# A change to a kernel

A Trainium2 kernel in Tile. Each change is traced through the code before it is run; then its result is given, and at the end why.

## The inputs

From the reference program:

~~~python
D_MODEL = 1024
BATCH = 1
SEQ = 256
DEPTH = 2
GRID_W = 64
CTX_LEN = 256
FOURIER_WIDTH = 256
FOURIER_GROUPS = 4
FOURIER_GROUP_DIM = FOURIER_WIDTH // FOURIER_GROUPS
ATTN_WIDTH = D_MODEL - FOURIER_WIDTH
DIFF_HEAD_DIM = 64
DIFF_HEADS = ATTN_WIDTH // (2 * DIFF_HEAD_DIM)
DIFF_SUBHEADS = 2 * DIFF_HEADS
DIFF_V_DIM = 2 * DIFF_HEAD_DIM
MIX_WIDTH = FOURIER_WIDTH + ATTN_WIDTH
IN_WIDTH = FOURIER_WIDTH + 3 * ATTN_WIDTH
Q_OFF = FOURIER_WIDTH
K_OFF = FOURIER_WIDTH + ATTN_WIDTH
V_OFF = FOURIER_WIDTH + 2 * ATTN_WIDTH
Q_BLOCK = 128
ROPE_BASE = 10000.0
ROPE_AXIS_DIM = DIFF_HEAD_DIM // 2
N_EXPERTS = 16
N_GROUPS = 4
EXPERTS_PER_GROUP = N_EXPERTS // N_GROUPS
TOP_K = 2
D_EXPERT = D_MODEL // 2
ALPHA = (2 * DEPTH) ** 0.25
BETA = (8 * DEPTH) ** -0.25
LN_EPS = 1e-5
kernel_name = "hybrid_fourier_diffattn_grouped_moe_dit"
_drawn_inputs = setup_inputs
def setup_inputs(seed: int = 0) -> dict:
    key = jax.random.key(seed)
    ks = jax.random.split(key, 20)
    def n(k, shape, s):
        return jax.random.normal(k, shape, jnp.float32) * s
    C = FOURIER_GROUP_DIM
    return {
        "x": n(ks[0], (BATCH, SEQ, D_MODEL), 1.0),
        "c": n(ks[1], (BATCH, D_MODEL), 1.0),
        "ctx": n(ks[2], (BATCH, CTX_LEN, D_MODEL), 1.0),
        "c_ctx": n(ks[3], (D_MODEL,), 1.0),
        "w_mod": n(ks[4], (DEPTH, D_MODEL, 6 * D_MODEL), D_MODEL ** -0.5),
        "b_mod": n(ks[5], (DEPTH, 6 * D_MODEL), 0.02),
        "w_in": n(ks[6], (DEPTH, D_MODEL, IN_WIDTH), D_MODEL ** -0.5),
        "w_fourier": n(ks[7], (DEPTH, FOURIER_GROUPS, C, C), C ** -0.5),
        "lam_qk": n(ks[8], (DEPTH, 4, DIFF_HEAD_DIM), 0.1),
        "subln_g": 1.0 + n(ks[9], (DEPTH, DIFF_V_DIM), 0.02),
        "w_out": n(ks[10], (DEPTH, MIX_WIDTH, D_MODEL), MIX_WIDTH ** -0.5 * BETA),
        "ln_attn_g": 1.0 + n(ks[11], (DEPTH, D_MODEL), 0.02),
        "ln_attn_b": n(ks[12], (DEPTH, D_MODEL), 0.02),
        "ln_ffn_g": 1.0 + n(ks[13], (DEPTH, D_MODEL), 0.02),
        "ln_ffn_b": n(ks[14], (DEPTH, D_MODEL), 0.02),
        "w_router": n(ks[15], (D_MODEL, N_EXPERTS), D_MODEL ** -0.5),
        "router_bias": n(ks[16], (N_EXPERTS,), 0.01),
        "w_gate": n(ks[17], (DEPTH, N_EXPERTS, D_MODEL, D_EXPERT), D_MODEL ** -0.5),
        "w_up": n(ks[18], (DEPTH, N_EXPERTS, D_MODEL, D_EXPERT), D_MODEL ** -0.5),
        "w_down": n(ks[19], (DEPTH, N_EXPERTS, D_EXPERT, D_MODEL), D_EXPERT ** -0.5 * BETA),
    }
def setup_inputs(seed=0):
    import zlib
    import numpy as np
    out = dict(_drawn_inputs(seed))
    spreads = {}
    factors = {'lam_qk': 3.328, 'subln_g': 5.919}
    for name, (base, spread) in spreads.items():
        noise = np.random.default_rng([zlib.crc32(name.encode()), seed]).standard_normal(out[name].shape)
        drawn = base * np.exp(spread * noise) if base else spread * noise
        out[name] = __import__('jax').numpy.asarray(drawn.astype(out[name].dtype))
    for name, factor in factors.items():
        out[name] = (out[name] * factor).astype(out[name].dtype)
    return out
~~~

## The kernel

This version passes the check below. Parts that the changes do not touch are left out, as marked.

~~~python
import math
from contextlib import ExitStack
import numpy as np
import concourse.bacc as bacc
import concourse.bass as bass
import concourse.tile as tile
from concourse import mybir
from concourse._compat import with_exitstack
from concourse.bass_utils import run_bass_kernel_spmd
F32 = mybir.dt.float32
F32R = mybir.dt.float32r
BF16 = mybir.dt.bfloat16
I32 = mybir.dt.int32
AF = mybir.ActivationFunctionType
ALU = mybir.AluOpType
AX = mybir.AxisListType.X
P = 128
D = 1024
SEQ = 256
CTX = 256
DEPTH = 2
HEADS = 6
HD = 64
AW = 768
FW = 256
INW = FW + 3 * AW
NE = 16
KS = [3, 5]
# ... lines 29 to 37 stand in the diff
FE = 512
ALPHA = (2 * DEPTH) ** 0.25
EPS = 1e-5
BIG = float(1 << 20)
NEG = -3.0e38
SWAP = [(i + 16) % 32 for i in range(32)]
@with_exitstack
def tile_dit(ctx: ExitStack, tc: tile.TileContext, a: dict, out: bass.AP):
    nc = tc.nc
    big = ctx.enter_context(tc.tile_pool(name="big", bufs=1))
    cst = ctx.enter_context(tc.tile_pool(name="cst", bufs=1))
    wp = ctx.enter_context(tc.tile_pool(name="wp", bufs=3))
    t2p = ctx.enter_context(tc.tile_pool(name="t2p", bufs=6))
    sm = ctx.enter_context(tc.tile_pool(name="sm", bufs=2))
    ps = ctx.enter_context(tc.tile_pool(name="ps", bufs=2, space=bass.MemoryType.PSUM))
    def slot(tag, name, shape=None, dt=F32):
        return big.tile(shape or [P, 4096], dt, name=name, tag=tag)
    def t2(name, shape=None, dt=F32):
        return t2p.tile(shape or [P, 512], dt, name=name, tag="t2")
    def pm(name):
        return ps.tile([P, 2, 512], F32, name=name, tag="m")
    def pt(name, shape=None):
        return ps.tile(shape or [P, 4, P], F32, name=name, tag="t")
    def py(name, shape=None):
        return ps.tile(shape or [P, 512], F32, name=name, tag="y")
    V, S, G, T = nc.vector, nc.scalar, nc.gpsimd, nc.tensor
    ident = cst.tile([P, P], F32, name="ident")
    nc.sync.dma_start(ident, a["c_ident"])
    cin = t2("cin", [8, 2, P])
    nc.sync.dma_start(cin[:, 0], a["c"].rearrange("o (j p) -> (o j) p", p=P))
    nc.sync.dma_start(cin[:, 1], a["c_ctx"].rearrange("(j p) -> j p", p=P))
    xres = slot("X", "xres", [P, 4, D])
    def load_x(t):
        src = a["ctx"] if t < 2 else a["x"]
        nc.sync.dma_start(xres[:, t], src[0, (t % 2) * P:(t % 2 + 1) * P, :])
# ... lines 73 to 76 left out
    cps = pt("cps")
    for s in range(2):
        T.transpose(cps[:, s, 0:8], cin[:, s], ident[0:8, 0:8])
    S.activation(cs[:, :, 1], cps[:, 0, 0:8], AF.Silu)
    S.activation(cs[:, :, 0], cps[:, 1, 0:8], AF.Silu)
    mrow = [tc.dram_tile([2, 6 * D], F32, name=f"mrow{l}") for l in range(DEPTH)]
# ... lines 83 to 101 left out
    def load_mod(l, q, i, tag, after=None):
        src = a["w_mod"][l, :, 2048 * q:2048 * (q + 1)].rearrange("(j p) n -> p j n", p=P)[:, 2 * i:2 * i + 2, :]
        if isinstance(tag, list):
            ws = [slot(k, f"wm{l}{q}{i}{k}", [P, 2048]) for k in tag]
            for jj, w in enumerate(ws):
# ... lines 107 to 118 left out
    def mod_tiles(l, q, tags):
        def bias():
            bt = t2(f"bt{l}{q}")
# ... lines 122 to 130 left out
        acc = (py if l else pt)(f"mod{l}{q}", [P, 512])
        for i in range(4):
            w = wmod.pop((l, q, i)) if (l, q, i) in wmod else load_mod(l, q, i, tags[i % len(tags)])
            for jj in range(2):
                j = 2 * i + jj
                for g in range(4):
                    mm_ = T.matmul(acc[32 * g:32 * g + 32, :], cs[:, j, :], w[jj][:, 512 * g:512 * g + 512],
                                   start=j == 0, stop=j == 7, tile_position=(0, 32 * g)).ins
                    if late and not first:
                        first.append(mm_)
                        behind(mm_, lnm[1], True)
# ... lines 142 to 145 left out
        ev = t2(f"ev{l}{q}")
        V.tensor_tensor(ev, acc, bt, op=ALU.add)
        if q == 2:
            V.tensor_scalar(ev[0:64], ev[0:64], 1.0, None, op0=ALU.add)
        if q == 0:
            tp = pt(f"modtp{l}")
            for c in range(4):
                T.transpose(tp[:, c], ev[:, c * P:(c + 1) * P], ident)
# ... lines 154 to 156 left out
        else:
            for s in range(2):
                nc.scalar.dma_start(
                    mrow[l][s, 2048 * q:2048 * (q + 1)].rearrange("(g n) -> g n", n=512), ev[s:128:32, :])
# ... lines 161 to 163 left out
    iq = ident.rearrange("p (v q r) -> p v q r", v=2, q=2)
# ... lines 165 to 171 left out
    def first_bias(hf):
        bt = t2(f"btf{hf}")
# ... lines 174 to 178 left out
    def first_half(hf, ws, bt):
        acc = pt(f"modf{hf}", [P, 512])
        for i in range(2):
            for jj in range(0, 4, 2):
                for v in range(2):
                    for odd in range(2):
                        r = 32 * (2 * v + odd)
                        j = 4 * i + jj + odd
                        T.matmul(acc[r:r + 32, :], cs[:, j, :], ws[i][:, jj + odd, v],
                                 start=j < 2, stop=j > 5, tile_position=(0, r))
            yield
        ev = t2(f"evf{hf}")
        V.tensor_tensor(ev, acc, bt, op=ALU.add)
        tp = pt(f"modtpf{hf}", [P, 4, 4])
# ... lines 193 to 197 left out
    def run_all(g):
        for _ in g:
            pass
    def bcast_rows(dst, src):
        for k in range(dst.shape[1]):
            nc.scalar.dma_start(dst[:, k], src[k:k + 1].to_broadcast([P, src.shape[1]]))
    def spread_rows(dst, src):
        nc.scalar.dma_start(dst[0:1], src.unsqueeze(0))
# ... lines 206 to 210 left out
    LO, HI = slice(0, SPL), slice(SPL, D)
    def cut(n):
        return slice(0, n), slice(n, D)
# ... lines 214 to 222 left out
    def ln_stats(src, nm, eng=V):
# ... lines 224 to 230 left out
        if eng is G:
# ... lines 232 to 237 left out
        return S.activation(dst, src, AF.Identity, bias=mv[:, 3:4], scale=mv[:, 2:3]).ins
    def split(raw, nm, place=None):
        if place is None:
            wh = wp.tile([P] + list(raw.shape[1:]), F32R, name="wh" + nm, tag="wh")
            wl = wp.tile([P] + list(raw.shape[1:]), F32R, name="wl" + nm, tag="wl")
        else:
            wh, wl = (place[:, v].rearrange("p (j n) -> p j n", j=raw.shape[1]) for v in range(2))
        S.activation(wh, raw, AF.Copy)
        V.tensor_tensor(wl, raw, wh.bitcast(F32), op=ALU.subtract)
        return wh, wl
    def mm3(o, xh, xl, wh, wl, start, stop):
        T.matmul(o, xh, wh, start=start, stop=False)
        T.matmul(o, xl, wh, start=False, stop=False)
        return T.matmul(o, xh, wl, start=False, stop=stop).ins
# ... lines 252 to 254 left out
    nall = [z[:, t] for z in (slot(k, "n" + k, [P, 2, D]) for k in ("QA", "QB")) for t in range(2)]
# ... lines 256 to 265 left out
    for t in range(4):
        mv = ln_stats(xres[:, t], f"a0{t}")
        ln_apply(nall[t], xres[:, t], mv)
        for hf in range(2):
            tp = pt(f"ntp0{t}{hf}")
            for c in range(4):
                j = 4 * hf + c
                T.transpose(tp[:, c], nall[t][:, j * P:(j + 1) * P], ident)
            if hf:
                V.tensor_copy(nT[:, 4 * hf:4 * hf + 4, t * P:(t + 1) * P], tp)
            else:
                S.activation(nT[:, 4 * hf:4 * hf + 4, t * P:(t + 1) * P], tp, AF.Copy)
# ... lines 278 to 289 left out
    nc.sync.dma_start(rbias, a["router_bias"].rearrange("(o e) -> o e", o=1).to_broadcast([P, NE]))
    rt0 = t2("rt0", [P, 2, P])
# ... lines 292 to 298 left out
    iota1 = cst.tile([P, P], BF16, name="iota1")
    G.tensor_copy(iota1, rt0[:, 1])
    info = cst.tile([P, KS[0] + 2, 4, 6], BF16, name="info")
    for c in range(2):
        G.tensor_copy(info[:, :, :, 3 * c], rtab[:, 32:33].unsqueeze(2).to_broadcast([P, KS[0] + 2, 4]))
        G.tensor_copy(info[:, :, :, 3 * c + 1], rtab[:, 40:44].unsqueeze(1).to_broadcast([P, KS[0] + 2, 4]))
# ... lines 305 to 309 left out
    held, copy, one, expert = rtab[:, 72:74], rtab[:, 74:75], rtab[:, 75:76], rtab[:, 76:77]
    steps64, copies = rtab[:, 80:88], rtab[:, 88:96]
    scal = []
    def head_scalars():
        for l in range(DEPTH):
            lam_init = 0.8 - 0.6 * math.exp(-0.3 * l)
            lqt = t2(f"lqt{l}", [P, 4, HD])
            nc.sync.dma_start(lqt, a["lam_qk"][l:l + 1].to_broadcast([P, 4, HD]))
            lpr = t2(f"lpr{l}", [P, 2, HD])
# ... lines 319 to 327 left out
    def attention_phase(l, combine=None, rtags=None):
# ... lines 329 to 333 left out
        def act_first(jq):
            js = slice(2 * jq, 2 * jq + 2)
# ... lines 336 to 343 left out
            S.activation(hh_[:, js], nT[:, js], AF.Copy)
# ... lines 345 to 347 left out
        def act_tile(t):
            s = t // 2
            comb = combine(t)
            while True:
                with ExitStack() as st:
                    for ins in lead if t < 2 else ():
                        st.enter_context(tc.issue_after(ins))
                    if next(comb, 0) == 0:
                        break
                yield
            mv = ln_stats(xres[:, t], f"a{l}{t}")
            n = xres[:, t] if t < 2 else wp.tile([P, D], F32, name=f"n{l}{t}", tag="wl")
            ln_apply(n, xres[:, t], mv)
# ... lines 361 to 363 left out
            for hf in range(2):
                tp = pt(f"ntp{l}{t}{hf}")
                for c in range(4):
                    j = 4 * hf + c
                    turned[0] = T.transpose(tp[:, c], n[:, j * P:(j + 1) * P], ident).ins
                full = t2(f"nf{l}{t}{hf}", [P, 4, P])
                for c in range(4):
                    j = 4 * hf + c
                    if hf or t != 2:
                        S.activation(full[:, c], tp[:, c], AF.Identity, scale=modT[l][:, 1, j, s:s + 1],
                                     bias=modT[l][:, 0, j, s:s + 1])
                    else:
                        V.tensor_scalar(full[:, c], tp[:, c], modT[l][:, 1, j, s:s + 1],
# ... lines 377 to 379 left out
                c1 = S.activation(dh, full, AF.Copy).ins
                c2 = V.tensor_tensor(dl, full, dh.bitcast(F32), op=ALU.subtract).ins
# ... lines 382 to 389 left out
        else:
# ... lines 391 to 399 left out
            for _ in zip(*first):
# ... lines 401 to 420 left out
        def rope(dst, lat, nm):
            w = t2("rp" + nm, [P, 2, SEQ])
# ... lines 423 to 444 left out
        def proj(ti):
# ... lines 446 to 451 left out
            while len(banks) < min(4, len(jobs)):
                m = pm(f"pj{l}{ti}{len(banks)}")
                banks += [m[:, 0], m[:, 1]]
            while len(banks) < len(jobs):
                banks.append(py(f"pjy{l}{ti}{len(banks)}"))
            for jq in range(4):
                wh, wl = split(w[:, 2 * jq:2 * jq + 2], f"i{l}{ti}{jq}")
                for bi, (kind, c, nn, ix) in enumerate(jobs):
                    o = banks[bi]
                    for jj in range(2):
                        j = 2 * jq + jj
                        st, sp = j == 0, j == 7
                        cc = slice(c - c0, c - c0 + nn)
                        if kind in "uv":
                            tk = slice(ix * P, ix * P + P)
                            mm3(o[:, 0:nn], hh_[:, j, tk], hl_[:, j, tk], wh[:, jj, cc], wl[:, jj, cc], st, sp)
                        else:
                            tk = slice(256, 512) if (last and kind == "q") else slice(0, 512)
                            turned[0] = mm3(o[:, tk], wh[:, jj, cc], wl[:, jj, cc], hh_[:, j, tk], hl_[:, j, tk],
# ... lines 471 to 481 left out
            for bi, (kind, c, nn, ix) in enumerate(jobs):
# ... lines 483 to 549 left out
        for _ in mods:
# ... lines 551 to 557 left out
                wraw[i] = wp.tile([P, 2, 512], F32, name=f"wor{l}{i}", tag="wl")
# ... lines 559 to 630 left out
        def weighted(t, h, e, mx, ob, ssq):
# ... lines 632 to 636 left out
            at = t2("at" + nm, [P, 4, P])
# ... lines 638 to 662 left out
        NT = len(lt)
# ... lines 664 to 685 left out
        def out_tile(t):
            fast = t == order[-1]
            dst = otb[fast]
            yp = [py(f"yo{l}{t}{b}") for b in range(2)]
# ... lines 690 to 733 left out
            n = wp.tile([P, D], F32, name=f"h2{l}{t}", tag="wl")
# ... lines 735 to 745 left out
                hp = wp.tile([P, D], F32, name=f"hp{l}{t}", tag="wl")
# ... lines 747 to 856 left out
        V.tensor_tensor(sel, sc, rbias.unsqueeze(1).to_broadcast([P, NT, NE]), op=ALU.add)
# ... lines 858 to 882 left out
        V.tensor_tensor(o1, s4, bc4(v1, n4), op=ALU.is_equal)
        V.tensor_tensor(v2, v2, v3, op=ALU.max)
        V.tensor_tensor(o1, o1, desc4.unsqueeze(1).to_broadcast([P, n4, 4]), op=ALU.mult)
        V.tensor_tensor(gs_, v1, v2, op=ALU.add)
        V.tensor_reduce(m1, o1, axis=AX, op=ALU.max)
        gv = gs_.rearrange("p (t g) -> p t g", g=4)
        V.tensor_reduce(mg, gv, axis=AX, op=ALU.max)
        V.tensor_tensor(o1, o1, bc4(m1, n4), op=ALU.is_equal)
        V.tensor_tensor(gsel, gv, bc4(mg, NT), op=ALU.is_equal)
        V.scalar_tensor_tensor(s2, o1, NEG, s4, op0=ALU.mult, op1=ALU.add)
        V.tensor_tensor(gsel, gsel, desc4.unsqueeze(1).to_broadcast([P, NT, 4]), op=ALU.mult)
        V.tensor_tensor(o2, s2, bc4(v2, n4), op=ALU.is_equal)
        V.tensor_reduce(mg, gsel, axis=AX, op=ALU.max)
        V.tensor_tensor(o2, o2, desc4.unsqueeze(1).to_broadcast([P, n4, 4]), op=ALU.mult)
        V.tensor_tensor(gsel, gsel, bc4(mg, NT), op=ALU.is_equal)
        V.tensor_reduce(m1, o2, axis=AX, op=ALU.max)
        gb = gsel.rearrange("p t g -> p (t g)").unsqueeze(2).to_broadcast([P, n4, 4])
        V.tensor_tensor(o1, o1, gb, op=ALU.mult)
        V.tensor_tensor(o2, o2, bc4(m1, n4), op=ALU.is_equal)
        V.tensor_tensor(o2, o2, gb, op=ALU.mult)
        ok1, ok2 = (o.rearrange("p (t g) i -> p t (g i)", g=4) for o in (o1, o2))
        ob = sm.tile([P, 4, NE], BF16, name=f"ob{l}", tag="r_ob", bufs=1)[:, 0:NT]
        V.tensor_tensor(ob, ok1, ok2, op=ALU.add)
# ... lines 906 to 934 left out
        nm = nbig + n["M"] + MORE[l]
# ... lines 936 to 941 left out
    def slots(l, NT, rt, pl):
# ... lines 943 to 965 left out
                    V.tensor_scalar(c, rest, float(P) if k == "X" else 0.0, None, op0=ALU.is_gt)
# ... lines 967 to 982 left out
                    V.tensor_scalar(b, b, float(pl["nm"]), None, op0=ALU.add)
# ... lines 984 to 1032 left out
        def rank(s, t):
            return rp[:, t, s:s + 1] if s < ks else rw[:, 0, t, ENTRY[s - ks]:ENTRY[s - ks] + 1]
# ... lines 1035 to 1045 left out
    def weight_ring(l, parts, other):
        ring = {"halves": parts, "i": 0, "n": 0}
        places = {}
# ... lines 1049 to 1075 left out
    HALF = [slice(512 * hf, 512 * hf + 512) for hf in range(2)]
# ... lines 1077 to 1082 left out
    def products(half_weight, weight, place):
        acs = {}
        def gate_up(parts, x, wg, wu, nm, by_row=None):
# ... lines 1086 to 1097 left out
        def silu(nm, i, n, gu):
            sg = t2(f"sg{nm}{i}")
# ... lines 1100 to 1102 left out
        def gate_up_split(x, wg, wu, nm, by_row):
            gu = pm("gu" + nm)
            for i, wt in enumerate((wg, wu)):
                w = weight(wt, f"w{i}{nm}")
                for jq in range(4):
                    wh, wl = split(w[jq // 2][:, 2 * (jq % 2):2 * (jq % 2) + 2], f"{i}{nm}{jq}", place())
                    for jj in range(2):
                        j = 2 * jq + jj
                        mm3(gu[:, i], *x(j), wh[:, jj], wl[:, jj], j == 0, j == 7)
# ... lines 1112 to 1116 left out
        def gate_up_pairs(parts, x, wg, wu, nm, by_row):
            gus = [pm(f"gu{nm}0")]
            w = [[None, None], [None, None]]
            for h in range(2):
                for i, wt in enumerate((wg, wu)):
# ... lines 1122 to 1125 left out
            def pair(k, j):
                n, gu = parts[k], gus[k]
                for i, r in enumerate((64, 0)):
                    for c in range(0, 64, n):
                        m = 8 * n
                        T.matmul(gu[r + c:r + c + n, 0, 0:m], x[k](j), row(i, j)[:, m * (c // n):m * (c // n + 1)],
                                 start=j == 0, stop=j == 7, tile_position=(0, r + c))
            late = 4
            for j in range(8):
                if parts[0] == P:
                    if j % 2 == 0:
                        ws = [split(w[i][j // 4][:, j % 4:j % 4 + 2], f"{i}{nm}{j}", place()) for i in range(2)]
                    for i, (wh, wl) in enumerate(ws):
                        mm3(gus[0][:, i], *x[0](j), wh[:, j % 2], wl[:, j % 2], j == 0, j == 7)
                else:
                    pair(0, j)
                if len(parts) > 1 and j >= late:
                    if j == late:
                        gus.append(pm(f"gu{nm}1"))
# ... lines 1145 to 1148 left out
            sgs = [silu(nm, k, n, gu) for k, (n, gu) in enumerate(zip(parts, gus))]
            yield
            for k, (n, gu) in enumerate(zip(parts, gus)):
                finish(nm, k, n, gu, sgs[k], by_row)
            yield
        def act_t(parts, nm):
            res = []
            for i, n in enumerate(parts):
                ac, keep = acs.pop((nm, i))
                r, m = SHAPE[n]
                tp = pt(f"acp{nm}{i}", [P, m // P, r])
                for c in range(m // P):
                    T.transpose(tp[:, c], ac[0:r, c * P:(c + 1) * P], ident[0:r, 0:r])
                if n == P:
                    h_, l_ = (t2(f"at{nm}{v}", [P, 4, n], F32R) for v in range(2))
                    S.activation(h_, tp, AF.Copy)
# ... lines 1165 to 1167 left out
                at = t2(f"at{nm}{i}", [P, m // P, r])
                S.activation(at, tp, AF.Copy)
                q = [at[:, j] for j in range(4)] if n == SMALL else [
                    at[:, j % 2, TINY * (j // 2):TINY * (j // 2) + TINY] for j in range(4)]
                res.append((n, q, keep))
            return res
        def down(ats, w, nm):
            res = []
            for k, (n, at, keep) in enumerate(ats):
                if n == P:
                    yp = [(py(f"yp{nm}{hf}"), HALF[hf]) for hf in range(2)]
                    for j in range(4):
                        wh, wl = split(w[j // 2][:, j % 2:j % 2 + 1], f"d{nm}{j}", place())
                        for y, cols in yp:
                            mm_ = mm3(y, at[0][:, j], at[1][:, j], wh[:, 0, cols], wl[:, 0, cols], j == 0, j == 3)
                else:
                    m = 8 * n
                    yp = [(keep[n * c:n * c + n, 0:m], slice(m * c, m * c + m)) for c in range(P // n)]
                    for j in range(4):
                        for c, (y, cols) in enumerate(yp):
                            mm_ = T.matmul(y, at[j], w[j // 2][:, j % 2, cols], start=j == 0, stop=j == 3,
                                           tile_position=(0, n * c)).ins
                res.append(yp)
            return res, mm_
        return gate_up, act_t, down
    def places_of(g, tl, rank, nm, dt=F32R):
        n = sum(z[2] for z in g)
        sw = t2("sw" + nm, [P, 2, P])
        c = 0
        for s, off, m in g:
            for i, t in enumerate(tl):
                hot(V, sw[:, i, c:c + m], rank(s, t), off)
            c += m
        bp = pt("bk" + nm, [P, 2, P])
        for i in range(2):
            T.transpose(bp[0:n, i], sw[:, i, 0:n], ident)
        bk = t2("bs" + nm, [P, 2, P], dt)
        S.activation(bk[0:n], bp[0:n], AF.Copy)
        return bk[0:n]
    def parts_of(d, z):
        S.activation(d[0], z, AF.Copy)
        V.tensor_tensor(d[1], z, d[0].bitcast(F32), op=ALU.subtract)
    def placed(o, bk, y):
        for v in range(2):
            T.matmul(o, bk, y[v], start=v == 0, stop=v == 1)
    def moe_far(l, lt, hd, yd, lgs, rtags):
        NT = len(lt)
# ... lines 1215 to 1218 left out
        SIZE, PARTS, ENTRY, NSL, NM = (pl[k] for k in ("size", "parts", "entry", "nsl", "nm"))
        NX = len(PARTS)
        XT = slot("HH", f"xT{l}", [P, 2, 2, 8, P], F32R)
        XY = slot("HL", f"xg{l}", [P, 4, D])
# ... lines 1223 to 1228 left out
        slot_table, slot_ranks, rank, share, shares = slots(l, NT, rt, pl)
        QX = []
        npl = [0]
        def place():
            npl[0] += 1
            if npl[0] == 4:
                QX.append(slot("QA", f"qx{l}", [P, 2, D], F32R))
# ... lines 1236 to 1238 left out
        gate_up, act_t, down = products(half_weight, weight, place)
# ... lines 1240 to 1245 left out
        def onehot(s, nm, eng):
            se = t2("se" + nm, [P, 4, P], BF16)[:, 0:NT, 0:SIZE[s]]
            for t in range(NT):
                hot(eng, se[:, t], rank(s, t))
            return se
        def dispatch(e0, en):
            ip = pt(f"ip{l}{e0}", [P, en, 6])
            n = SIZE[e0]
# ... lines 1254 to 1258 left out
        def slot_idx(s, tag="r_ix"):
            n = SIZE[s]
            inf = info[:, ks + s % 2, 0:NT]
            V.scalar_tensor_tensor(inf[:, :, 4], shares(s), float(TT), toff[:, 0:NT], op0=ALU.mult, op1=ALU.add)
            ip = pt(f"ips{l}{s}", [P, 6])[0:n]
# ... lines 1264 to 1267 left out
            finish_idx(ix[0:n], ip.unsqueeze(1), 1, f"s{l}{s}")
# ... lines 1269 to 1278 left out
        def transp(xg, n, nm):
            if n < P:
                x = t2("xs" + nm, [P, 8, n])
                tp = pt(f"xtp{nm}", [P, 8, n])
                for c in range(8):
                    T.transpose(tp[:, c], xg[0:n, c * P:(c + 1) * P], ident[0:n, 0:n])
                S.activation(x, tp, AF.Copy)
# ... lines 1286 to 1288 left out
            for hf in range(2):
                tp = pt(f"xtp{nm}{hf}")
                for c in range(4):
                    T.transpose(tp[:, c], xg[:, (4 * hf + c) * P:(4 * hf + c + 1) * P], ident)
                d = [x[:, v, 4 * hf:4 * hf + 4] for v in range(2)]
                S.activation(d[0], tp, AF.Copy)
# ... lines 1295 to 1297 left out
        def put(e, yp, ix, n, nm):
            ys = yout[e % len(yout)]
            for y, cols in yp:
                S.activation(ys[0:n, cols], y, AF.Copy)
            scattered[0] = G.indirect_dma_start(
                out=yd, out_offset=bass.IndirectOffsetOnAxis(ap=ix[0:n, 1:2], axis=0),
                in_=ys[0:n], in_offset=None, bounds_check=2 * TT - 1, oob_is_err=False).ins
        def add_back(s, yp, nm):
            wx = sm.tile([P, 2, 4], F32, name="wx" + nm, tag="r_wx")
            wd_ = wx[:, 1, 0:NT]
            G.tensor_tensor(wd_, cw[:, 1, 0:NT], cw[:, 0, 0:NT], op=ALU.subtract)
            G.tensor_tensor(wd_, wd_, shares(s), op=ALU.mult)
            G.tensor_tensor(wx[:, 0, 0:NT], wd_, cw[:, 0, 0:NT], op=ALU.add)
            n = SIZE[s]
            bk = places_of([(s, 0, n)], [NT - 2, NT - 1], rank, nm, F32)
            yf = wp.tile([P, D], F32, name="yf" + nm, tag="wl")[0:n]
            for c, (y, cols) in enumerate(yp):
                V.tensor_tensor(yf[:, cols], y, bc[n * c:n * c + n, 1, cols], op=ALU.mult)
            for t in range(2):
                o = pm(f"ab{nm}{t}")
                for hf in range(2):
                    T.matmul(o[:, hf], bk[:, t], yf[:, HALF[hf]], start=True, stop=True)
                xt_ = xres[:, 2 + t]
                added[0] = V.scalar_tensor_tensor(xt_, o.rearrange("p h n -> p (h n)"),
                                                  wx[:, 0, NT - 2 + t:NT - 1 + t], xt_,
                                                  op0=ALU.mult, op1=ALU.add).ins
        ixs = {e: idx[:, e] for e in range(ks)}
        gathered, xts = {}, {}
        def fetch(e):
            gathered[e] = gather(ixs[e], SIZE[e])
        def further(s):
            ixs[s] = slot_idx(s)
        def take(e):
            xts[e] = transp(gathered[e], SIZE[e], f"{l}_{e}")
# ... lines 1332 to 1343 left out
        def start(e):
            wg, wu, wds[e] = expert_weights(l, ne, e, ENTRY)
            gens[e] = gate_up(PARTS[e], xts[e], wview(wg, 8), wview(wu, 8), f"{l}_{e}")
        def steps(e, n):
            for _ in range(n):
                next(gens[e])
        def fore(e):
            return FORE0[SIZE[e] < P]
# ... lines 1352 to 1360 left out
        def add_y(YL, t):
            ti = lt.index(t)
            y0, y1 = (YL[:, 2 * (t % 2) + k] for k in range(2))
            xt_ = xres[:, t]
            S.activation(y0, y0, AF.Copy, scale=cw[:, 0, ti:ti + 1])
            lo, hi = cut(SPL if t >= 2 else SPL2)
            S.activation(y1[:, hi], y1[:, hi], AF.Copy, scale=cw[:, 1, ti:ti + 1])
            S.activation(xt_[:, hi], xt_[:, hi], AF.Copy, scale=ALPHA)
# ... lines 1369 to 1373 left out
        for e in range(NX):
            nm = f"{l}_{e}"
            if e == NX - 2:
# ... lines 1377 to 1379 left out
                ring.update(halves=left, i=0)
                bc = slot("VT", f"bcE{l}", [P, 4, D])
                bcast_rows(bc[:, 0:2], mrow[l][0:2, 5 * D:6 * D])
# ... lines 1383 to 1385 left out
            if e + 1 < NX:
                take(e + 1)
            if e + 1 + FD < NX:
                fetch(e + 1 + FD)
            steps(e, 9 - 1 - fore(e))
            if 0 < e < NX - 1 - ks:
                further(e + 1 + ks)
            wd = weight(dview(wds[e]), "wd" + nm)
            if e + 1 < NX:
                start(e + 1)
                steps(e + 1, 1)
            at = act_t(PARTS[e], nm)
            if e + 1 < NX:
                steps(e + 1, fore(e + 1) - 1)
            if e == NX - 1:
                YL = slot("KT", f"yl{l}", [P, 4, D])
# ... lines 1402 to 1407 left out
            (yp,), mm_ = down(at, wd, nm)
            done.append(mm_)
            if e == NX - 1:
                add_back(e, yp, nm)
            put(e, yp, ixs[e], SIZE[e], nm)
# ... lines 1413 to 1420 left out
        ring.update(halves=halves(free[3:]) + [("QA", 0), ("QB", 0)], i=0)
        n_s = nc.values_load(ne[0:1, NSL:NSL + 1], min_val=0, max_val=NM)
        stack = ExitStack()
        for i in range(MORE[l]):
            stack.enter_context(tc.If(n_s > pl["inline"] + i))
            s = NX + i
            nm = f"{l}_o{i}"
            wg, wu, wd = expert_weights(l, ne, s, ENTRY)
            ix = slot_idx(s, "r_ixo")
            run_all(gate_up([SMALL], transp(gather(ix, SMALL), SMALL, nm), wview(wg, 8), wview(wu, 8), nm))
            (yp,), _ = down(act_t([SMALL], nm), weight(dview(wd), "wd" + nm), nm)
            add_back(s, yp, nm)
            put(s, yp, ix, SMALL, nm)
# ... lines 1434 to 1437 left out
        def combine(t):
            xt_ = xres[:, t]
# ... lines 1440 to 1446 left out
    def moe_near(l, lt, hd, yd, lgs, rtags):
        NT = len(lt)
        ks = KS[l]
        pl = plan(l)
        SIZE, PARTS, ENTRY, NSL, NM = (pl[k] for k in ("size", "parts", "entry", "nsl", "nm"))
        NX = len(PARTS)
        groups = [list(range(ks))]
        for s in range(ks, NX):
            if SIZE[s] < P:
                if len(groups) == 1 or sum(SIZE[z] for z in groups[-1]) + SIZE[s] > 256:
                    groups.append([])
                groups[-1].append(s)
        HPs = slot("HL", f"hps{l}", [P, 2, 2, D], F32R)
        XS = slot("HH", f"xT{l}", [P, 2, 8, 256])
        acc = xres[:, 0:2]
        rt = routing(l, NT, lgs)
        sig, cw, rp, ok1, ok2, r4 = (rt[k] for k in ("sig", "cw", "rp", "ok1", "ok2", "r4"))
        for t in range(NT):
            S.activation(HPs[:, 0, t], acc[:, t], AF.Copy)
            V.tensor_tensor(HPs[:, 1, t], acc[:, t], HPs[:, 0, t].bitcast(F32), op=ALU.subtract)
        slot_table, slot_ranks, rank, share, _ = slots(l, NT, rt, pl)
# ... lines 1468 to 1473 left out
        def two():
            return [wp.tile([P, D], F32, name=f"w{k}x{l}", tag=k) for k in ("wh", "wl")]
        other = {5: lambda: [slot("QA", f"wq{l}", [P, 2048])], 12: lambda: [slot("QB", f"wu{l}", [P, 2048])]}
        other.update({i: two for i in (13, 14, 15)})
        ring, half_weight, weight = weight_ring(l, halves(rtags), other)
        gate_up, act_t, down = products(half_weight, weight, lambda: None)
# ... lines 1480 to 1484 left out
        def YB():
            if "y" not in late:
                late["y"] = slot("QA", f"yb{l}", [P, 2, 2, 512], F32R)
            return late["y"]
        def parts_(s):
            p = PARTS[s] if s < NX else [SMALL]
            return [(s, sum(p[:i]), n) for i, n in enumerate(p)]
        def group_hot(g, eng, nm):
            se = t2("sg" + nm, [P, 2, 256], F32R)
            c = sum(SIZE[s] for s in g)
            while c < 256:
                n = min(64, 256 - c)
                eng.tensor_scalar(se[:, :, c:c + n], iota1[:, 0:n].unsqueeze(1).to_broadcast([P, 2, n]), -1.0, None,
                                  op0=ALU.is_equal)
                c += n
            c = 0
            for s, off, n in (z for s in g for z in parts_(s)):
                for t in range(NT):
                    last_ = hot(eng, se[:, t, c:c + n], rank(s, t), off)
# ... lines 1504 to 1506 left out
        def by_rows(g, se, nm):
            todo = [z for s in g for z in parts_(s)]
            o = pt("wr" + nm, [P, 6])
            w = sm.tile([P, 6], F32, name="wr" + nm, tag="r_wr", bufs=4)
            c = 0
            for i, (s, off, n) in enumerate(todo):
                r = SHAPE[n][0]
                for q in range(0, r, n):
                    for t in range(NT):
                        kw = dict(tile_position=(0, q)) if n == TINY else {}
# ... lines 1517 to 1522 left out
            small = [i for i, z in enumerate(todo) if z[2] < P]
            if small:
                V.tensor_copy(w[0:64, small[0]:small[-1] + 1], o[0:64, small[0]:small[-1] + 1])
        def gather(g, k, se, ps_, nm):
            x = XS[:, k % 2]
            for c2 in ps_:
                o = pt(f"xtp{nm}{c2}", [P, 2, 256])
                for i in range(2):
                    c = 2 * c2 + i
                    for n, (v, t) in enumerate((v, t) for v in range(2) for t in range(NT)):
                        T.matmul(o[:, i], HPs[:, v, t, c * P:(c + 1) * P], se[:, t], start=n == 0, stop=n == 3)
                S.activation(x[:, 2 * c2:2 * c2 + 2], o, AF.Copy)
            c = 0
            for s in g:
                xts[s] = [(lambda o_, n_: lambda j: x[:, j, o_:o_ + n_])(c, SIZE[s])]
# ... lines 1538 to 1590 stand in the diff
        weights()
        by_rows(groups[0], se0, f"{l}g0")
        slot_ranks()
        gens, wds, ses = {}, {}, {}
        def start(e):
            wg, wu, wds[e] = expert_weights(l, ne, e, ENTRY)
            gens[e] = gate_up(PARTS[e], xts[e], wview(wg, 8), wview(wu, 8), f"{l}_{e}",
                              lambda i: row_weights[e, sum(PARTS[e][:i])])
        def steps(e, n):
            for _ in range(n):
                next(gens[e])
        def take(k, ps_=range(4)):
            if k not in ses:
                ses[k] = group_hot(groups[k], V, f"{l}g{k}")[0]
                by_rows(groups[k], ses[k], f"{l}g{k}")
# ... lines 1606 to 1610 left out
        takes = {}
        for k in range(1, len(groups)):
            e = max(1, groups[k - 2][-1] + 1 if k > 1 else 1, groups[k][0] - 2)
            for i in range(2):
                takes.setdefault(min(e + i, groups[k][0] - 1), []).append((take, k, [2 * i, 2 * i + 1]))
        for s in (s for s in range(NX) if SIZE[s] >= P):
            takes.setdefault(s - 1, []).append((take_big, s))
        start(0)
        with tc.issue_after(sig), tc.issue_after(first_se):
            steps(0, FORE1)
        for e in range(NX):
            nm = f"{l}_{e}"
            if e == NX - 4:
                gate, lng, lnb = (wp.tile([P, 1, D], F32, name=f"{n}E{l}", tag="wh") for n in "ghb")
# ... lines 1625 to 1631 stand in the diff
                    tt2(acc[:, t], acc[:, t], gate[:, 0], ALU.mult)
                    tt2(xt_, xt_, acc[:, t], ALU.add)
            steps(e, 1)
            for f, *args in takes.get(e, ()):
                f(*args)
            with tc.issue_after(done[-1]) if done else ExitStack():
                steps(e, 9 - 1 - FORE1)
            wd = weight(dview(wds[e]), "wd" + nm)
            if e + 1 < NX:
                with tc.issue_after(done[-1]) if done else ExitStack():
                    start(e + 1)
                    steps(e + 1, 1)
# ... lines 1644 to 1661 stand in the diff
            stack.enter_context(tc.If(n_s > pl["inline"] + i))
            s = NX + i
            nm = f"{l}_o{i}"
            wg, wu, wd = expert_weights(l, ne, s, ENTRY)
            se = group_hot([s], G, nm)[0]
            by_rows([s], se, nm)
# ... lines 1668 to 1675 stand in the diff
            mv = ln_stats(xt_, f"e{l}{t}", G)
            ln_affine(xt_, mv, lng[:, 0], lnb[:, 0], *cut(SPL1))
            yield
            nc.sync.dma_start(out[0, (t - 2) * P:(t - 1) * P, :], xt_)
            yield
        return combine
    combine, free = moe_far(0, *attention_phase(0))
    combine = moe_near(1, *attention_phase(1, combine, free))
    gens = [combine(t) for t in (2, 3)]
    for _ in zip(*gens):
        pass
    for g in gens:
        run_all(g)
def _consts():
# ... lines 1690 to 1692 left out
    row = (tok // 64).astype(np.float32)
# ... lines 1694 to 1722 left out
    for l in range(DEPTH):
        for e in range(KS[l]):
            rt[ex == e, 72 + l] = -ROWS[ORDER[l][e]][0]
# ... lines 1726 to 1728 left out
    rt[:, 80:88] = np.arange(8) * SMALL
# ... lines 1730 to 1740 left out
def kernel(**inputs):
    ins = {n: np.asarray(inputs[n]) for n in _INS}
    ins.update(_consts())
# ... lines 1744 to 1746 left out
    out = nc.dram_tensor("out", (1, SEQ, D), F32, kind="ExternalOutput").ap()
# ... lines 1748 to 1751 left out
~~~

## The check

Each version is built for the chip and then run in the instruction-level simulator with its race detector on. The run must end, and the outputs must be finite and agree with the reference within bounds. A version can fail by a data race, a semaphore race, a deadlock, NaN or inf, wrong values, a read of memory that it has not written, or a refusal by the build. The simulator fills memory that was never written with NaN and refuses most reads of bytes that still belong to an earlier tile. Tile gives a tile its slot at its first write; tiles of one tag take their slots in the order in which the code first writes them, while other ready work may be reordered; a deadlock over slots is found when the kernel is built.

## Change 1, to the kernel above

~~~diff
--- before.py
+++ after.py
@@ -29,9 +29,9 @@
 SMALL = 64
 TINY = 32
 PACE = 3
-ROWS = {"X": [P, SMALL], "L": [P], "M": [SMALL], "S": [TINY]}
-ORDER = ["LLM" "LMLMLSLMLSLMS", "SSSSS" "XSMSLMSMSS"]
-MORE = [12, 8]
+ROWS = {"X": [P, TINY], "L": [P], "M": [SMALL], "S": [TINY]}
+ORDER = ["LLM" "LMLMLSLMLSLMS", "SSSSS" "XSSLMSSMMS"]
+MORE = [12, 9]
 FORE0 = [4, 2]
 FORE1 = 3
 NG = 4
@@ -1538,53 +1538,90 @@
                 c += SIZE[s]
         def gather_big(s, se, nm):
             x = XB()
-            if SIZE[s] > P:
-                xr = t2("xr" + nm, [P, 8, SMALL])
+            m = SIZE[s] - P
+            if m:
+                xr = t2("xr" + nm, [P, 8, m])
             for c in range(8):
                 o = pt(f"xtb{nm}{c}", [P, 2, 256])
                 for v in range(2):
                     for t in range(NT):
                         T.matmul(o[:, v], HPs[:, v, t, c * P:(c + 1) * P], se[:, t], start=t == 0, stop=t == NT - 1)
                 S.activation(x[:, c], o[:, :, 0:P], AF.Copy)
-                if SIZE[s] > P:
-                    V.tensor_copy(xr[:, c], o[:, 0, P:P + SMALL])
-                    V.tensor_tensor(xr[:, c], xr[:, c], o[:, 1, P:P + SMALL], op=ALU.add)
+                if m:
+                    V.tensor_copy(xr[:, c], o[:, 0, P:P + m])
+                    V.tensor_tensor(xr[:, c], xr[:, c], o[:, 1, P:P + m], op=ALU.add)
             xts[s] = [lambda j: (x[:, j, 0], x[:, j, 1])]
-            if SIZE[s] > P:
+            if m:
                 xts[s].append(lambda j: xr[:, j])
         pending, done, gated = [], [], {}
         def places(g, nm, direct=False):
             return places_of(g, range(NT), rank, nm, F32 if direct else F32R)
-        def keep(part, yp, direct=False):
+        def keep(part, yp):
+            n = part[2]
+            if n == P:
+                ys = [[t2(f"yl{l}_{part[0]}{v}{hf}", dt=F32R) for hf in range(2)] for v in range(2)]
+                for hf, (y, _) in enumerate(yp):
+                    parts_of([ys[v][hf] for v in range(2)], y)
+                return ys
             k = sum(z[2] for z in pending)
-            n = part[2]
             pending.append(part)
-            if direct:
-                gated.update({hf: t2(f"yg{l}_{part[0]}{hf}")[0:n] for hf in range(2)})
-            for c, (y, cols) in enumerate(yp):
+            for y, cols in yp:
                 hf, d = cols.start // 512, slice(cols.start % 512, (cols.stop - 1) % 512 + 1)
-                if direct:
-                    V.tensor_tensor(gated[hf][:, d], y, gate[n * c:n * c + n, 0, cols], op=ALU.mult)
-                else:
-                    parts_of([YB()[k:k + n, v, hf, d] for v in range(2)], y)
+                parts_of([YB()[k:k + n, v, hf, d] for v in range(2)], y)
         begun = set()
-        def add_back(bk, nm, direct=False):
+        def add_back(bk, nm, ys=None):
             n = bk.shape[0]
-            pending.clear()
+            if ys is None:
+                ys = [[YB()[0:n, v, hf] for hf in range(2)] for v in range(2)]
+                pending.clear()
             for t in range(NT):
                 for hf in range(2):
                     o = py(f"ab{nm}{t}{hf}")
-                    if direct:
-                        T.matmul(o, bk[:, t], gated[hf], start=True, stop=True)
-                    else:
-                        placed(o, bk[:, t], [YB()[0:n, v, hf] for v in range(2)])
-                    d = xres[:, 2 + t, HALF[hf]] if direct else acc[:, t, HALF[hf]]
-                    if direct or t in begun:
+                    placed(o, bk[:, t], [ys[v][hf] for v in range(2)])
+                    d = acc[:, t, HALF[hf]]
+                    if t in begun:
                         V.tensor_tensor(d, d, o, op=ALU.add)
                     else:
                         V.tensor_copy(d, o)
-                if not direct:
-                    begun.add(t)
+                begun.add(t)
+        def add_direct(part, yp, nm):
+            s, _, n = part
+            bk = places([part], nm, True)
+            gated = [t2(f"yg{nm}{hf}")[0:n] for hf in range(2)]
+            for c, (y, cols) in enumerate(yp):
+                hf, d = cols.start // 512, slice(cols.start % 512, (cols.stop - 1) % 512 + 1)
+                V.tensor_tensor(gated[hf][:, d], y, gate[n * c:n * c + n, 0, cols], op=ALU.mult)
+            for t in range(NT):
+                for hf in range(2):
+                    o = py(f"ab{nm}{t}{hf}")
+                    T.matmul(o, bk[:, t], gated[hf], start=True, stop=True)
+                    d = xres[:, 2 + t, HALF[hf]]
+                    V.tensor_tensor(d, d, o, op=ALU.add)
+        def last_places(part, nm):
+            sw = t2("sw" + nm, [P, 2, P])
+            for t in range(NT):
+                V.tensor_scalar(sw[:, t].rearrange("p (q n) -> p q n", q=4),
+                                iota1[:, 0:TINY].unsqueeze(1).to_broadcast([P, 4, TINY]), rank(part[0], t), None,
+                                op0=ALU.is_equal)
+            bp = pt("bk" + nm, [P, 2, P])
+            for t in range(NT):
+                T.transpose(bp[:, t], sw[:, t], ident)
+            bk = t2("bs" + nm, [P, 2, P])
+            S.activation(bk, bp, AF.Copy)
+            return bk
+        def add_last(bk, y, nm):
+            yg = t2("yg" + nm, [P, 256])
+            V.tensor_tensor(yg, y, gateq, op=ALU.mult)
+            o = [pm(f"ab{nm}{h}") for h in range(2)]
+            for t in range(NT):
+                for q in range(4):
+                    r = slice(TINY * q, TINY * q + TINY)
+                    T.matmul(o[q // 2][:, q % 2, 256 * t:256 * t + 256], bk[r, t], yg[r], start=True, stop=True,
+                             tile_position=(TINY * q, 0))
+            for t in range(NT):
+                for hf in range(2):
+                    d = xres[:, 2 + t, HALF[hf]].rearrange("p (q n) -> p q n", q=2)
+                    V.tensor_tensor(d, d, o[hf][:, :, 256 * t:256 * t + 256], op=ALU.add)
         se0, first_se = group_hot(groups[0], V, f"{l}g0")
         ne = slot_table()
         gather(groups[0], 0, se0, range(4), f"{l}g0")
@@ -1625,7 +1662,11 @@
                 spread_rows(gate, mrow[l][1:2, 5 * D:6 * D])
                 spread_rows(lng, a["ln_ffn_g"][l:l + 1])
                 spread_rows(lnb, a["ln_ffn_b"][l:l + 1])
-            if e == NX - 2:
+                gateq = wp.tile([P, 256], F32, name=f"gq{l}", tag="wl")
+                for q in range(4):
+                    nc.scalar.dma_start(gateq[TINY * q:TINY * q + TINY],
+                                        mrow[l][1:2, 5 * D + 256 * q:5 * D + 256 * q + 256].to_broadcast([TINY, 256]))
+            if e == NX - 1:
                 for t in range(NT):
                     xt_ = xres[:, 2 + t]
                     S.activation(xt_, xt_, AF.Copy, scale=ALPHA)
@@ -1644,18 +1685,27 @@
             at = act_t(PARTS[e], nm)
             if e + 1 < NX:
                 steps(e + 1, FORE1 - 1)
-            direct = e >= NX - 2
             mine = parts_(e)
-            groups_ = [pending + mine[:1]] + [[z] for z in mine[1:]]
-            room = sum(z[2] for z in groups_[-1])
-            flush = [True] * (len(mine) - 1) + [direct or e == NX - 3 or room + PARTS[e + 1][0] > P or room % PARTS[e + 1][0]]
-            bks = [places(g, f"{nm}{i}", direct) if f else None for i, (g, f) in enumerate(zip(groups_, flush))]
+            if e == NX - 1:
+                bk = last_places(mine[0], nm)
+                _, mm_ = down(at, wd, nm)
+                add_last(bk, at[0][2][:, 0:256], nm)
+                break
+            small = [z for z in mine if z[2] < P]
+            full = pending + small
+            room = sum(z[2] for z in full)
+            nxt_ = [z[2] for e_ in range(e + 1, NX) for z in parts_(e_) if z[2] < P]
+            flush = small and (e == NX - 2 or (nxt_ and (room + nxt_[0] > P or room % nxt_[0])))
+            large = places(mine[:1], f"{nm}l") if mine[0][2] == P else None
+            bk = places(full, nm) if flush else None
             yps, mm_ = down(at, wd, nm)
             done.append(mm_)
-            for i, (z, yp, bk) in enumerate(zip(mine, yps, bks)):
-                keep(z, yp, direct)
-                if bk is not None:
-                    add_back(bk, f"{nm}{i}", direct)
+            for z, yp in zip(mine, yps):
+                ys = keep(z, yp)
+                if ys is not None:
+                    add_back(large, f"{nm}l", ys)
+            if flush:
+                add_back(bk, nm)
         n_s = nc.values_load(ne[0:1, NSL:NSL + 1], min_val=0, max_val=NM)
         stack = ExitStack()
         for i in range(MORE[l]):
@@ -1668,8 +1718,7 @@
             gather([s], i, se, range(4), nm)
             run_all(gate_up([SMALL], xts[s], wview(wg, 8), wview(wu, 8), nm, lambda i_: row_weights[s, 0]))
             (yp,), _ = down(act_t([SMALL], nm), weight(dview(wd), "wd" + nm), nm)
-            keep(parts_(s)[0], yp, True)
-            add_back(places(parts_(s), nm, True), nm, True)
+            add_direct(parts_(s)[0], yp, nm)
         stack.close()
         def combine(t):
             xt_ = xres[:, t]
~~~

### Trace

1. The hunks, in order.
- Constants: "X" becomes [128, 32]; layer 1's order becomes "SSSSS" "XSSLMSSMMS" (15 entries, NX = 15); MORE[1] goes from 8 to 9.
- gather_big: the remainder width is `m = SIZE[s] - P`; `xr` (tag t2) is [P, 8, m].
- keep/add_back: a 128-row part goes to four new t2 tiles `ys` and no longer to YB (slot QA). New add_direct, last_places (t2 `sw`, `bk`; PSUM tag "t") and add_last (t2 `yg`, two PSUM tiles of tag "m", `gateq`).
- At `e == NX - 4`: new `gateq`, tag "wl", written by four scalar-queue DMAs from mrow. The gating block moves from NX-2 to NX-1.
- Loop tail: new flush rule; the last entry takes last_places/add_last and breaks.
- If-blocks: add_direct replaces keep/add_back with direct=True.

2. Sizes. Entries: 0-4 S(32), 5 X(160), 6 S, 7 S, 8 L, 9 M, 10 S, 11 S, 12 M, 13 M, 14 S. The groups are [0..4] (160), then [6,7,9,10,11,12] = 32+32+64+32+32+64 = 256, which does not exceed 256, then [13,14] = 96. The loop `while c < 256` fills the rest. The inline capacity changes and MORE[1] grows by one; `plan` and `slots` are left out, so coverage of the slots is not checked here.

3. gather_big with m = 32: `o[:, 0, P:P + m]` is columns 128..160 of 256, and `xr[:, c]` is [P, 32]. In `pair` for k = 1, n = 32, m = 256, c runs 0 and 32, with outputs `gu[r+c : r+c+32, 0, 0:256]` at 64, 96, 0, 32. These are four quadrants, and the shapes agree with `x[k](j)` of 32 columns.

4. Flush rule by hand (pending rows, next small part):
- e0: room 32; e1: 64; e2: 96; each has next 32, so no flush.
- e3: 128+32 > 128, flush.
- e4: 32.
- e5: small (5,128,32), room 64, next 32, no flush; the large part is added through `ys`.
- e6: 96. e7: 128, next 64, flush.
- e8: `small` is empty, no flush.
- e9: 64, next 32, no flush. e10: 96. e11: 128, flush.
- e12: 64, next 64, no flush. e13 = NX-2: 128, flush.
Do YB rows overflow or land misaligned? The offsets k are 0,32,64,96 / 0,32,64,96 / 0,64,96 / 0,64, so each 64-row part starts at 0 or 64 and the total never passes 128. `places(full)` orders columns as `pending` does. For e5's remainder `places_of` applies `off` = 128, at the e7 flush. Nothing is pending at e14.

5. Moved gating. `acc` is last added to at e13, and the block at `e == NX - 1` multiplies `acc` by `gate` and adds it into `xt_` before add_last. `begun` is set at e3, so `acc` is first written by `V.tensor_copy(d, o)` as required. Entry 13 is therefore gated through acc once, and entry 14 through `gateq` once.

6. t2 pressure at e5 (bufs=6). `large = places(...)` leaves `bs` live until the last add_back matmul. act_t leaves `h_`, `l_` and the small `at`, and `down` consumes them before `ys` is written. Entry 6's gate_up has advanced FORE1 = 3 steps, short of silu by the count `9 - 1 - FORE1` still to come. The four `ys` plus `bs` make five live tiles out of six. `down` for n == P takes both "y" slots for `yp`; keep frees them before `py("ab...")` asks, so no cycle forms there. At e8 the count is the same.

7. `gateq` in tag "wl" (bufs=3), live from e11 to e14. Who else takes "wl"? `two()` allocates one "wh" and one "wl" tile for ring turns 13, 14, 15, and `split` with `place` returning None allocates both. `gate, lng, lnb` take all three "wh" slots at e11; `gate` is read up to `add_direct` in the If-blocks, and `lng` and `lnb` in `combine` at the very end. A `two()` or `split` written after e11 would therefore already wait forever on "wh" in the passing kernel. Splits occur only for n == P, last at e8, whose down precedes e11. With the new order the ring's turns 13-15 may fall elsewhere; weight_ring is left out, so their position is not decided here. From the printed lines, `gateq` takes one slot of three and is released at add_last, which needs no further "wl" tile.

8. gateq contents. Partitions 32q..32q+32 receive gate columns 256q..256q+256. `down` with n = 32 gives `yp = keep[32c:32c+32, 0:256]` for columns 256c..256c+256, with c from 0 to 3. `at[0][2]` is `keep`, so `[:, 0:256]` covers all 128 partitions, each written by a matmul. `V.tensor_tensor(yg, y, gateq)` has one PSUM input and one SBUF input, both from partition 0, which is legal. The DMA repeats its source only. The mrow row 1 is the same as in `spread_rows(gate, ...)`.

9. last_places. `sw[:, t]` holds the one-hot over `iota1[:, 0:32]` four times, and the transpose gives `bk[32q+i, t, token]`, all 128 rows written. The `hot` helper is left out, so its match with a plain is_equal at off 0 is not shown. group_hot's `is_equal` with -1.0 for empty columns is consistent with iota starting at or above 0.

10. add_last banks. Each `pm` tile is [P, 2, 512] fp32, two banks. Row tile q writes `o[q // 2][:, q % 2, ...]`: q0 to o0 bank 0, q1 to o0 bank 1, q2 to o1 bank 0, q3 to o1 bank 1. The Trainium skill, PSUM — Partial Sum Buffer, states that different row tiles must not write one bank at once; here each bank has a single row tile. t = 1 writes columns 256..512 with start=True, which clears bits and leaves t = 0's data, and nothing accumulates later. `bk[r, t]` and `yg[r]` both start at 32q, matching `tile_position=(32q, 0)`. The read `o[hf][:, :, 256t:...]` maps q to column 512·hf + 256·(q%2) = 256q, which is correct.

11. Does tag "m" (bufs=2) deadlock on `o[0]`, `o[1]`? If `keep` is the entry's `gu` tile, it holds one slot until `yg` is computed, which needs neither `o`. No entry 15 has started. The first matmul needs `yg`, so `keep` is released by then, and both slots are free.

12. add_direct. `bk`, the `gated` tiles and the matmuls repeat the removed direct path with n = 64: two column halves of 512, and `gate[64c:64c+64]`. `places` now precedes the gating, and three t2 tiles are live. `done` lacks entry 14, but the break leaves no printed reader.

13. Weighing. No printed line yields a certain fault. The possible ones are a slot deadlock in t2, "wl" or the weight ring under the new order, and wrong values from the slot plan, each depending on omitted lines. The riskiest new access is the row-tiled matmul set in add_last, closed by `o[q // 2][:, q % 2, 256 * t:256 * t + 256]`, which gives each row tile its own bank. The version is expected to pass.

Verdict before the run: it passes the check (chance of passing: 66 in 100).

### Result

The version passed the check. It also gave the right result on a Trainium2 chip.

## Why change 1 passed

A near version failed with a data race:

~~~text
PsumBankConflict: PSUM bank conflict (core 0): PE WRITE(ab1_140_9973) and the earlier PE WRITE(ab1_140_9973) both use PSUM bank 2, partitions 0-31, and nothing orders them: the earlier instruction is PE instruction #4467 and engine PE is only synchronized with PE instructions through #4466. PSUM collision: two Tensor Engine matmuls from different row tiles (stationary operands at SBUF partitions 0 and 32, tiling mode 32x128) write the same PSUM bank quadrant (partitions 0-127 and 0-127) without ordering. The PE array runs different row tiles of one tiling mode concurrently; on trn2 this is NRT error 1004 (PSUM_COLLISION) at 4 or more fp32 columns per matmul and silently wrong sums at 1-2 col [cut]
~~~

From that version to this one:

~~~diff
--- before.py
+++ after.py
@@ -1613,13 +1613,14 @@
             yg = t2("yg" + nm, [P, 256])
             V.tensor_tensor(yg, y, gateq, op=ALU.mult)
+            o = [pm(f"ab{nm}{h}") for h in range(2)]
             for t in range(NT):
-                o = pm(f"ab{nm}{t}")
                 for q in range(4):
                     r = slice(TINY * q, TINY * q + TINY)
-                    T.matmul(o[:, q // 2, 256 * (q % 2):256 * (q % 2) + 256], bk[r, t], yg[r], start=True, stop=True,
+                    T.matmul(o[q // 2][:, q % 2, 256 * t:256 * t + 256], bk[r, t], yg[r], start=True, stop=True,
                              tile_position=(TINY * q, 0))
+            for t in range(NT):
                 for hf in range(2):
-                    d = xres[:, 2 + t, HALF[hf]]
-                    V.tensor_tensor(d, d, o[:, hf], op=ALU.add)
+                    d = xres[:, 2 + t, HALF[hf]].rearrange("p (q n) -> p q n", q=2)
+                    V.tensor_tensor(d, d, o[hf][:, :, 256 * t:256 * t + 256], op=ALU.add)
         se0, first_se = group_hot(groups[0], V, f"{l}g0")
         ne = slot_table()
~~~

The place most likely to break is `add_last`, where, for each `t`, four matmuls with `tile_position=(TINY * q, 0)` run as different row tiles, each writing output partitions 0-127. The deciding rule is stated both in the message and in the Trainium skill, PSUM — Partial Sum Buffer: different row tiles of one tiling mode must not write one bank quadrant without ordering. The two agree, including error 1004 at 4 or more fp32 columns.

The near version wrote `o[:, q // 2, 256 * (q % 2):256 * (q % 2) + 256]`. A `pm` tile is [P, 2, 512] fp32, two banks, so q = 0 and q = 1 shared a bank. The message names stationary operands at partitions 0 and 32 writing `ab1_140` in bank 2, which is that pair at t = 0. Disjoint columns did not separate them.

This version writes `o[q // 2][:, q % 2, 256 * t:256 * t + 256]`: two tiles, four banks, one row tile per bank. Both t share a bank but come from the same row tile; the second `start=True` clears bits, not data, and nothing accumulates afterwards. The read `o[hf][:, :, 256 * t:256 * t + 256]` puts q on columns 256q. The chip run also gave the right result.

The trace in hindsight. Step 10 decided it: q0 to q3 land in four separate banks. In step 2 the printed order recounts to 15 entries, groups 160, 256, 96, so it stands. Steps 6, 7, 9 and 11 rested on left-out lines or a guess: where gate_up yields, `weight_ring`, `hot`, and what `keep` is; step 2 left `plan` and `slots` unchecked. The pass settles, for these inputs, the slot doubts on t2, "wl" and "m", the ring's turns, and slot coverage with `MORE = [12, 9]`.

To carry over. When a change adds matmuls with differing row `tile_position`, map each row tile's output to its PSUM bank and quadrants, and check that no two row tiles of one tiling mode share one without ordering; disjoint columns within a bank are not enough.
